# A change to a kernel

A Trainium2 kernel in Tile. Each change is traced through the code before it is run; then its result is given, and at the end why.

## The inputs

From the reference program:

~~~python
D_MODEL = 1024
BATCH = 1
SEQ = 256
DEPTH = 1
N_MEM = 256
D_FF = 2816
NORM_EPS = 1e-6
NEG_INF = -1e30
FORCE_SCORE = 1e4
NSA_HEADS = 8
NSA_GROUPS = 2
NSA_HPG = NSA_HEADS // NSA_GROUPS
NSA_HEAD_DIM = 64
CMP_BLOCK = 32
CMP_STRIDE = 16
CMP_HIDDEN = 256
SEL_BLOCK = 64
SEL_TOPK = 16
WINDOW = 512
WIN_QBLOCK = 128
SEL_QCHUNK = 16
REL_BUCKETS = 32
REL_MAX_DIST = 128
DN_HEADS = 4
DN_HEAD_DIM = 128
DN_CONV = 4
DN_CHUNK = 64
X_HEADS = 4
X_HEAD_DIM = 128
N_BRANCH = 3
NSA_Q = NSA_HEADS * NSA_HEAD_DIM
NSA_KV = NSA_GROUPS * NSA_HEAD_DIM
DN_W = DN_HEADS * DN_HEAD_DIM
X_W = X_HEADS * X_HEAD_DIM
IN_SPLITS = (NSA_Q, 6 * NSA_KV, 3 * NSA_HEADS, 3 * DN_W, DN_HEADS, DN_HEADS, DN_W, X_W)
IN_WIDTH = NSA_Q + 6 * NSA_KV + 3 * NSA_HEADS + 3 * DN_W + 2 * DN_HEADS + DN_W + X_W
DEPTH_2 = 2
D_CONV = D_MODEL // 2
D_POOL = D_MODEL // 2
CONV_K = 31
POOL_WINDOWS = (2, 4, 8, 16)
N_POOL_GROUPS = len(POOL_WINDOWS)
POOL_GROUP = D_POOL // N_POOL_GROUPS
N_BRANCHES = 2
def setup_inputs(seed=0):
    out = dict(first_inputs(seed))
    for name, value in second_inputs(seed + 1).items():
        if name != "x":
            out[name + "_2"] = value
    return out
def setup_inputs(seed=0):
    import zlib
    import numpy as np
    out = dict(_drawn_inputs(seed))
    spreads = {}
    factors = {'ffn1_pre_norm': 2.872,
     'ffn1_post_norm': 4.124,
     'cmp_pos_k': 8.0,
     'dn_out_norm': 3.703,
     'mem_norm': 8.0,
     'mix_post_norm': 4.019,
     'ffn2_pre_norm': 4.852,
     'ffn2_post_norm': 6.469,
     'mixer_norm_g_2': 5.493,
     'b_ada_2': 3.068,
     'conv_b_2': 8.0,
     'conv_ln_g_2': 8.0,
     'conv_ln_b_2': 8.0,
     'b_conv_out_2': 8.0,
     'pool_scale_2': 3.626,
     'ffn_norm_g_2': 3.329,
     'b_router_group_2': 8.0,
     'b_router_expert_2': 8.0}
    for name, (base, spread) in spreads.items():
        noise = np.random.default_rng([zlib.crc32(name.encode()), seed]).standard_normal(out[name].shape)
        drawn = base * np.exp(spread * noise) if base else spread * noise
        out[name] = jnp.asarray(drawn.astype(out[name].dtype))
    for name, factor in factors.items():
        out[name] = (out[name] * factor).astype(out[name].dtype)
    return out
~~~

## The kernel

This version passes the check below. Parts that the changes do not touch are left out, as marked.

~~~python
import numpy as np
from contextlib import ExitStack
import concourse.bass as bass
import concourse.bacc as bacc
import concourse.tile as tile
from concourse import mybir
from concourse.bass_utils import run_bass_kernel_spmd
F32 = mybir.dt.float32
F32R = mybir.dt.float32r
AF = mybir.ActivationFunctionType
ALU = mybir.AluOpType
AX = mybir.AxisListType
PSUM = bass.MemoryType.PSUM
T = 256
KD = 8
# ... lines 16 to 30 left out
class Packer:
    def __init__(self):
        self.parts = []
        self.off = {}
        self.width = 0
# ... lines 36 to 40 left out
        self.off[name] = (self.width, arr.shape[1])
# ... lines 42 to 44 left out
        return np.ascontiguousarray(np.concatenate(self.parts, 1).astype(np.float32, copy=False))
def pack_ffn(w_gate, w_up, w_down):
    wg = np.asarray(w_gate)
    both = np.concatenate([wg, np.asarray(w_up)], 1)
    nh = wg.shape[1] // 128
# ... lines 50 to 63 left out
    same = (i[:, None] // 64) == (i[None, :] // 64)
# ... lines 65 to 88 left out
W_IN_DN = 1304
def pack(inp):
    I = {n: np.asarray(v) for n, v in inp.items()}
    g = {n: Packer() for n in ("base", "mix", "l2")}
    base, mix = g["base"], g["mix"]
# ... lines 94 to 105 left out
    dn = W_IN_DN
# ... lines 107 to 119 left out
    wp = w[:, cols]
    d["win"] = blocks(wp, order_nk(KD, wp.shape[1] // 128))
    tk = np.concatenate([np.arange(512 + 3 * 128, 512 + 4 * 128), np.arange(512 + 5 * 128, 512 + 6 * 128),
# ... lines 123 to 129 left out
    for n in ("nsa", "dn", "mem"):
        wb = I["w_branch_" + n][0]
        if n == "nsa":
            perm = np.concatenate([np.concatenate([np.arange(c * 64, c * 64 + 64), np.arange((4 + c) * 64, (4 + c) * 64 + 64)]) for c in range(4)])
            wb = wb[perm]
# ... lines 135 to 163 left out
    for l in range(2):
# ... lines 165 to 180 left out
        d[f"ppw{l}"] = np.ascontiguousarray(pw.reshape(128, 1024))
# ... lines 182 to 184 left out
        d[f"edn{l}"] = np.ascontiguousarray(q("w_expert_down").reshape(32, 2, 128, 1024).transpose(0, 2, 1, 3).reshape(32, 128, 2048))
    for n, p in g.items():
# ... lines 187 to 193 stand in the diff
        self.cp = es.enter_context(tc.tile_pool(name="const", bufs=1))
        self.ring = es.enter_context(tc.tile_pool(name="ring", bufs=ring))
# ... lines 196 to 201 stand in the diff
        self.load_consts("base", self.cp)
        zf = self.ring.tile([128, 2048], F32, name="zf", tag="raw")[:, 0:512]
        nc.vector.memset(zf, 0.0)
        self.zr = self.cp.tile([128, 512], F32R, name="zr")
        nc.vector.tensor_copy(self.zr, zf)
    def load_consts(self, grp, pool):
        w = sum(x[1] for x in self.off[grp].values())
        t = pool.tile([128, w], F32, name="c_" + grp, bufs=1)
# ... lines 210 to 219 stand in the diff
    S = C
    def load(self, ap, w=2048):
        pools = self.rings
        self.turn = (self.turn + 1) % sum(b for _, b in pools)
        i = self.turn
        for pool, b in pools:
            if i < b:
                break
            i -= b
# ... lines 229 to 254 stand in the diff
        nc.vector.tensor_tensor(lo, src, hi.bitcast(F32), ALU.subtract)
    def rsq(self, ss_ps, n, name):
        nc = self.nc
        s = self.t1([128, T], name + "s")
        r = self.wk.tile([128, T], F32, name=name, tag="rr", bufs=1)
        nc.scalar.activation(s, ss_ps, AF.Sqrt, bias=self.C("eps"), scale=1.0 / n)
        nc.vector.reciprocal(r, s)
        return r
    def sumsq(self, chunks, name):
        nc = self.nc
        ss = self.psw([128, T], name=name)
        n = len(chunks)
        for k, c in enumerate(chunks):
            sq = self.t1([128, T], "sq")
            nc.scalar.activation(sq, c, AF.Square)
            nc.tensor.matmul(ss, lhsT=self.C("ones"), rhs=sq, start=k == 0, stop=k == n - 1)
        return ss
    def normed(self, x, gain, name):
        nc = self.nc
        r = self.rsq(self.sumsq([x[:, k, :] for k in range(KD)], name + "ss"), 1024, name + "r")
        uh = self.b1.tile([128, KD, T], F32R, name="uh", tag="uh")
        ul = self.b1.tile([128, KD, T], F32R, name="ul", tag="ul")
        for k in range(KD):
            u = self.t1([128, T], "u")
# ... lines 279 to 305 stand in the diff
        NH = a[name + "_gu"].shape[0]
        self.zero_banks(acc)
        def down(jj, acts):
            w = self.wslot(a[name + "_dn"][jj])
            for n in range(KD):
                for i in range(2):
                    j = 2 * jj + i
                    out = acc[n // 2][:, n % 2, :]
                    self.mm3(out, w, i * KD + n, acts[i], 0, False, j == NH - 1 and n % 2 == 1)
        pend = None
        acts = []
        for j in range(NH):
            w = self.wslot(a[name + "_gu"][j])
            g = self.psw([128, 2, T], name="gu")
            for half in range(2):
                for k in range(KD):
                    self.mm3(g[:, half, :], w, half * KD + k, u, k, k == 0, k == KD - 1)
            sg = self.t1([128, T], "sg")
            nc.scalar.activation(sg, g[:, 0, :], AF.Silu)
            ac = self.t1([128, T], "ac")
            nc.vector.tensor_tensor(ac, sg, g[:, 1, :], ALU.mult)
            ah = self.wk.tile([128, 1, T], F32R, name="ah", tag="ah", bufs=5)
# ... lines 328 to 379 stand in the diff
        return self.wk.tile(shape, dt, name=name, tag="t2", bufs=self.n2)
    def t1(self, shape, name, dt=F32):
        return self.wk.tile(shape, dt, name=name, tag="t1", bufs=self.n1)
    def tr(self, out, in_, ident=None):
        n = in_.shape[0]
# ... lines 385 to 393 stand in the diff
        u = self.normed(x, "mix_pre_norm", "mp")
        uh, ul = u
# ... lines 396 to 417 stand in the diff
        sg = small([128, 2, 28], "sgate")
# ... lines 419 to 421 left out
        nc.vector.tensor_tensor(z, gab[:, :, 24:28], C("dtb").unsqueeze(1).to_broadcast([128, 2, 4]), ALU.add)
# ... lines 423 to 447 left out
        def wchunk(ci, name):
            sl = ci // 2
# ... lines 450 to 456 left out
        for ci in range(12):
# ... lines 458 to 486 left out
        for tt in range(2):
# ... lines 488 to 501 left out
        for tt in range(2):
# ... lines 503 to 510 left out
        for tt in range(2):
            tk = slice(tt * 128, tt * 128 + 128)
            pk = self.pc([128, 4, 128], "pk")
# ... lines 514 to 518 left out
            pv = self.pc([128, 4, 128], "pv")
# ... lines 520 to 559 left out
        for s in (2, 4, 8, 16, 32):
            for tt in range(2):
# ... lines 562 to 566 left out
                pt = self.pc([128, 4, 128], "pt")
# ... lines 568 to 576 left out
        for tt in range(2):
# ... lines 578 to 631 left out
        dnh, dnl = self.t4([128, 4, T], "dnh", F32R), self.t4([128, 4, T], "dnl", F32R)
# ... lines 633 to 635 left out
        for h2 in range(2):
            rb = self.pc([128, 2, T], "rbo")
            for j in range(2):
                h = h2 * 2 + j
                nc.tensor.matmul(rb[:, j, :], lhsT=C("ident")[0:4, h:h + 1].to_broadcast([4, 128]), rhs=ro, start=True, stop=True)
# ... lines 641 to 665 stand in the diff
                    pr_ = slice(par * 64, par * 64 + 64)
                    for hf in range(2):
                        src = ps[pr_, hf * 16:hf * 16 + 240].rearrange("p (c j r) -> p j c r", c=15, j=8, r=2)[:, :, :, par]
# ... lines 669 to 675 stand in the diff
            tt_ = self.t1([30, 256], "cth")
# ... lines 677 to 712 stand in the diff
                                 rhs=kcz.rearrange("p a b -> p (a b)"), start=True, stop=True)
        for tt in range(2):
            nb = (7, 15)[tt]
            o0 = (159, 31)[tt]
            lg = Pc[:, tt, :, :, 0:nb]
# ... lines 718 to 721 left out
            nc.vector.tensor_tensor(lg, lg, mx.unsqueeze(3).to_broadcast([128, 4, 2, nb]), ALU.subtract)
# ... lines 723 to 726 left out
            nc.vector.tensor_tensor(sm, sm, sg[:, tt, 0:8].rearrange("p (a c) -> p c a", a=2), ALU.mult)
# ... lines 728 to 742 stand in the diff
                    for g in range(2):
                        nc.vector.tensor_tensor(Pv[0][:, :, g, :], pl[0][:, :, g, :],
                                                Tb[g][:, c:c + 1, 128:256].to_broadcast([128, 2, 128]), ALU.add)
# ... lines 746 to 752 stand in the diff
                        Pg.append([P2[b_][:, g, :] for g in range(2)])
# ... lines 754 to 760 left out
                for b_, g in grp:
                    nc.scalar.activation(Pg[b_][g], Pg[b_][g], AF.Exp, bias=mx[:, b_, g:g + 1], accum_out=sm[:, b_, g:g + 1])
                nc.vector.reciprocal(sm, sm)
                nc.vector.tensor_tensor(sm, sm, sg[:, tt, 8:24].rearrange("p (b a c) -> p b a c", b=2, a=2)[:, :, :, c], ALU.mult)
                for b_, g in grp:
                    nc.gpsimd.tensor_scalar(Pg[b_][g], Pg[b_][g], sm[:, b_, g:g + 1], None, ALU.mult)
                nkt = tt + 1
# ... lines 768 to 855 stand in the diff
            h_, l_ = mgh[ci // 4][:, ci % 4, :], mgl[ci // 4][:, ci % 4, :]
            nc.scalar.mul(h_, mg[ci], 0.5)
            nc.vector.scalar_tensor_tensor(l_, mg[ci], 0.5, h_.bitcast(F32), ALU.mult, ALU.subtract)
        hs = []
        for sl in range(4):
            w = self.wslot(a["wout"][sl])
            ps = self.pc([128, 2, T], "ho")
            for i in range(2):
# ... lines 864 to 895 stand in the diff
        sh = C(f"mod{l}")[:, which * 24:which * 24 + 8]
        for k in range(KD):
            u = self.t1([128, T], "u")
            nc.vector.scalar_tensor_tensor(u, x[:, k, :], C(f"modA{l}", which * 8 + k), r, ALU.mult, ALU.mult)
# ... lines 900 to 907 stand in the diff
        ul = wk.tile([128, KD, T], F32R, name="ul", tag="ul", bufs=1)
        for k, z, sh in self.modnorm(x, l, 0):
            nc.scalar.activation(uh[:, k, :], z, AF.Identity, bias=sh)
            nc.vector.scalar_tensor_tensor(ul[:, k, :], z, sh, uh[:, k, :].bitcast(F32), ALU.add, ALU.subtract)
        u = (uh, ul)
        slots = {}
        def chunk(ci, name):
            if ci // 2 not in slots:
                slots[ci // 2] = self.wslot(a[f"pin{l}"][ci // 2])
            ps = self.psw([128, T], name)
            self.dense(slots[ci // 2], (ci % 2) * KD, u, ps)
            return ps
# ... lines 920 to 925 stand in the diff
            nc.scalar.activation(t, pg, AF.Tanh, scale=0.5)
# ... lines 927 to 935 stand in the diff
            ps = chunk(8 + g, "pool")
            up = wk.tile([128, 16 + T], F32, name="up", tag="up", bufs=3)
            nc.gpsimd.memset(up[:, 0:16], 0.0)
            nc.scalar.copy(up[:, 16:], ps)
# ... lines 940 to 945 left out
            m = self.t1([128, T], "pm")
            nc.gpsimd.tensor_tensor(m[:, 0:16], s[:, 16:32], C("icount")[:, g * 16:g * 16 + 16], ALU.mult)
# ... lines 948 to 959 stand in the diff
            self.mm3(ps, wp, ci, (plh, pll), ci // 2, True, True)
            y = self.t1([128, T], "yb")
            nc.scalar.activation(y, ps, AF.Copy, scale=C(f"pool_scale{l}", ci))
            g = gt[8 + ci]
            nc.vector.scalar_tensor_tensor(g, g, 1.0, y, ALU.add, ALU.mult)
        ps = self.psw([128, T], "mu")
# ... lines 966 to 976 left out
        mh = wk.tile([128, KD, T], F32R, name="mh", tag="uh", bufs=1)
        ml = wk.tile([128, KD, T], F32R, name="ml", tag="ul", bufs=1)
        for sl in range(2):
            w = self.wslot(a[f"pco{l}"][sl])
            for i in range(4):
                ci = sl * 4 + i
# ... lines 983 to 991 left out
        for sl in range(4):
            w = self.wslot(a[f"pout{l}"][sl])
            for i in range(2):
                n = sl * 2 + i
                ps = self.psw([128, T], "xo")
                self.dense(w, i * KD, (mh, ml), ps)
# ... lines 998 to 1003 stand in the diff
        nc, a, C, wk = self.nc, self.a, self.C, self.wk
        def sm(shape, name):
            return wk.tile(shape, F32, name=name, bufs=1)
# ... lines 1007 to 1011 left out
        pl = self.psw([128, 2, 36], "rl")
        for tt in range(2):
# ... lines 1014 to 1018 left out
        for tt in range(2):
# ... lines 1020 to 1037 left out
        def first(out, v, m, n):
            tie = C(f"tie{n}").unsqueeze(1).to_broadcast([128, 2, n])
            t = sm([128, 2, n], f"fi{self.uid}")
            t2 = sm([128, 2], f"fj{self.uid}")
# ... lines 1042 to 1050 left out
        pr = sm([128, 2, 4, 8], "pr")
# ... lines 1052 to 1060 left out
        m2 = sm([128, 2], "m2")
# ... lines 1062 to 1064 left out
        e2 = sm([128, 2], "e2")
# ... lines 1066 to 1078 left out
        pk = self.psw([128, 2, 32], "rank")
# ... lines 1080 to 1102 left out
        acc = self.accs()
# ... lines 1104 to 1120 left out
        def up(p):
# ... lines 1122 to 1124 left out
            pt = self.psw([128, 256 + 4], "sT")
# ... lines 1126 to 1131 left out
            ST = wk.tile([128, T], F32R, name="ST", tag="ST", bufs=3)
# ... lines 1133 to 1136 left out
            ws = [[self.load(a[f"egu{l}"][2 * p + e, hf]) for hf in range(2)] for e in range(2)]
# ... lines 1138 to 1147 left out
        def dn(p, ST, cw, ac):
            wd = [self.load(a[f"edn{l}"][2 * p + e]) for e in range(2)]
            pt = self.psw([128, 2, 128], "aT")
# ... lines 1151 to 1218 left out
    def final(self, x, out):
        nc, C = self.nc, self.C
        with ExitStack() as es:
            self.phase("final", es)
            r = self.rsq(self.sumsq([x[:, k, :] for k in range(KD)], "fss"), 1024, "fr")
# ... lines 1224 to 1226 left out
            nc.sync.dma_start(out, o)
# ... lines 1228 to 1239 stand in the diff
        B = Body(tc, a, off, es)
        x = B.keep.tile([128, KD, T], F32, name="x")
# ... lines 1242 to 1253 stand in the diff
    d, off = pack(inputs)
    nc = bacc.Bacc("TRN2", target_bir_lowering=False, num_devices=1)
    arrays, aps = {}, {}
    for n, arr in d.items():
        arrays[f"in_{n}_dram"] = arr
        aps[n] = nc.dram_tensor(f"in_{n}_dram", arr.shape, mybir.dt.from_np(arr.dtype), kind="ExternalInput").ap()
# ... lines 1260 to 1265 left out
~~~

## The check

Each version is built for the chip and then run in the instruction-level simulator with its race detector on. The run must end, and the outputs must be finite and agree with the reference within bounds. A version can fail by a data race, a semaphore race, a deadlock, NaN or inf, wrong values, a read of memory that it has not written, or a refusal by the build. The simulator fills memory that was never written with NaN and refuses most reads of bytes that still belong to an earlier tile. Tile gives a tile its slot at its first write; tiles of one tag take their slots in the order in which the code first writes them, while other ready work may be reordered; a deadlock over slots is found when the kernel is built.

## Change 1, to the kernel above

~~~diff
--- before.py
+++ after.py
@@ -187,7 +187,7 @@
         d["c_" + n] = p.array()
     return d, {n: p.off for n, p in g.items()}
 class Body:
-    def __init__(self, tc, a, off, es, ring=4, hl=2):
+    def __init__(self, tc, a, off, es, ring=4, hl=3):
         self.tc, self.nc, self.a, self.off = tc, tc.nc, a, off
         nc = tc.nc
         self.es = es
@@ -196,6 +196,7 @@
         self.rings = [(self.ring, ring)]
         self.turn = 0
         self.nhl = hl
+        self.loeng = nc.vector
         self.keep = es.enter_context(tc.tile_pool(name="keep", bufs=1))
         self.dram = es.enter_context(tc.tile_pool(name="dram", bufs=1, space=bass.MemoryType.DRAM))
         self.tiles = {}
@@ -210,10 +211,11 @@
         self.nc.scalar.dma_start(t, self.a["c_" + grp])
         for n, (o, ww) in self.off[grp].items():
             self.tiles[n] = t[:, o:o + ww]
-    def phase(self, name, es, n1=6):
+    def phase(self, name, es, n1=6, nw=4):
         self.wk = es.enter_context(self.tc.tile_pool(name=name, bufs=2, reuse_waits="tile"))
         self.ps = es.enter_context(self.tc.tile_pool(name=name + "ps", bufs=1, space=PSUM, reuse_waits="tile"))
         self.n1 = n1
+        self.nw = nw
     def C(self, name, i=None, n=1):
         t = self.tiles[name]
         return t if i is None else t[:, i:i + n]
@@ -229,26 +231,42 @@
         t = pool.tile([128, 2048], F32, name="raw", tag="raw")
         self.nc.sync.dma_start(t[:, 0:w], ap)
         return t
-    def split(self, raw, w=2048):
+    def split(self, raw, w=2048, eng=None):
         nc = self.nc
-        hi = self.wk.tile([128, 2048], F32R, name="hi", tag="hi", bufs=self.nhl)
-        lo = self.wk.tile([128, 2048], F32R, name="lo", tag="lo", bufs=self.nhl)
-        nc.scalar.copy(hi[:, 0:w], raw[:, 0:w])
-        nc.vector.tensor_tensor(lo[:, 0:w], raw[:, 0:w], hi[:, 0:w].bitcast(F32), ALU.subtract)
-        return hi, lo
-    def wslot(self, ap):
-        return self.split(self.load(ap))
+        eng = eng or self.loeng
+        parts = []
+        hw = w // 2
+        for i in range(2):
+            hi = self.wk.tile([128, 1024], F32R, name="hi", tag="hi", bufs=self.nhl)
+            lo = self.wk.tile([128, 1024], F32R, name="lo", tag="lo", bufs=self.nhl)
+            src = raw[:, i * hw:(i + 1) * hw]
+            nc.scalar.copy(hi[:, 0:hw], src)
+            eng.tensor_tensor(lo[:, 0:hw], src, hi[:, 0:hw].bitcast(F32), ALU.subtract)
+            parts.append((hi, lo))
+        return parts
+    def wslot(self, ap, eng=None):
+        return self.split(self.load(ap), eng=eng)
     def mm3(self, out, w, b, x, k, start, stop):
+        nc = self.nc
+        hi, lo = w[b // 8]
+        b = b % 8
+        xh, xl = x
+        wh, wl = hi[:, b * 128:(b + 1) * 128], lo[:, b * 128:(b + 1) * 128]
+        nc.tensor.matmul(out, lhsT=wh, rhs=xh[:, k, :], start=start, stop=False)
+        nc.tensor.matmul(out, lhsT=wh, rhs=xl[:, k, :], start=False, stop=False)
+        nc.tensor.matmul(out, lhsT=wl, rhs=xh[:, k, :], start=False, stop=stop)
+    def mm3t(self, out, w, k, n, x, tt, start, stop):
         nc = self.nc
         hi, lo = w
         xh, xl = x
-        wh, wl = hi[:, b * 128:(b + 1) * 128], lo[:, b * 128:(b + 1) * 128]
-        r = nc.tensor.matmul(out, lhsT=wh, rhs=xh[:, k, :], start=start, stop=False)
-        nc.tensor.matmul(out, lhsT=wh, rhs=xl[:, k, :], start=False, stop=False)
-        nc.tensor.matmul(out, lhsT=wl, rhs=xh[:, k, :], start=False, stop=stop)
-        return r
-    def psw(self, shape, name="w", dt=F32, bufs=4):
-        return self.ps.tile(shape, dt, name=name, tag="w", bufs=bufs)
+        tk = slice(tt * 128, tt * 128 + 128)
+        c = slice(k[1] * n, k[1] * n + n)
+        k = k[0]
+        nc.tensor.matmul(out, lhsT=xh[:, k, tk], rhs=hi[:, c], start=start, stop=False)
+        nc.tensor.matmul(out, lhsT=xh[:, k, tk], rhs=lo[:, c], start=False, stop=False)
+        nc.tensor.matmul(out, lhsT=xl[:, k, tk], rhs=hi[:, c], start=False, stop=stop)
+    def psw(self, shape, name="w", dt=F32):
+        return self.ps.tile(shape, dt, name=name, tag="w", bufs=self.nw)
     def xsplit(self, src, hi, lo):
         nc = self.nc
         nc.scalar.copy(hi, src)
@@ -279,27 +297,30 @@
             nc.vector.scalar_tensor_tensor(u, x[:, k, :], self.S(gain, k), r, ALU.mult, ALU.mult)
             self.xsplit(u, uh[:, k, :], ul[:, k, :])
         return uh, ul
-    def postnorm(self, x, h, gain, coef, name):
+    def postnorm(self, x, h, gain, name):
         nc = self.nc
         r = self.rsq(self.sumsq(h, name + "ss"), 1024, name + "r")
         for k in range(KD):
             t = self.t1([128, T], "t")
             nc.vector.scalar_tensor_tensor(t, h[k], self.S(gain, k), r, ALU.mult, ALU.mult)
-            if coef != 1.0:
-                nc.vector.scalar_tensor_tensor(x[:, k, :], t, coef, x[:, k, :], ALU.mult, ALU.add)
-            else:
-                nc.gpsimd.tensor_tensor(x[:, k, :], t, x[:, k, :], ALU.add)
+            (nc.vector if k % 3 == 2 else nc.gpsimd).tensor_tensor(x[:, k, :], t, x[:, k, :], ALU.add)
+    def half(self, name):
+        t = self.keep.tile([128, KD], F32, name="half_" + name)
+        self.nc.vector.tensor_scalar(t, self.C(name), 0.5, None, ALU.mult)
+        self.tiles["half_" + name] = t
+        return "half_" + name
     def accs(self):
         return [self.ps.tile([128, 2, T], F32, name=f"acc{i}", tag=f"acc{i}") for i in range(4)]
     def zero_banks(self, acc):
         for t in acc:
             self.nc.tensor.matmul(t.rearrange("p a b -> p (a b)"), lhsT=self.zr[:, 0:128], rhs=self.zr,
                                   start=True, stop=False)
-    def ffn(self, x, name):
+    def ffn(self, x, name, side=None, extra=8):
         with ExitStack() as es:
+            self.extra_ring(es, extra)
             self.phase(name, es)
-            self.ffn_body(x, name)
-    def ffn_body(self, x, name):
+            self.ffn_body(x, name, side)
+    def ffn_body(self, x, name, side, mid=None):
         nc, a = self.nc, self.a
         u = self.normed(x, name + "_pre_norm", name + "p")
         acc = self.accs()
@@ -328,52 +349,64 @@
             al = self.wk.tile([128, 1, T], F32R, name="al", tag="al", bufs=5)
             self.xsplit(ac, ah[:, 0, :], al[:, 0, :])
             acts.append((ah, al))
+            if side is not None:
+                next(side, None)
+                if j % 8 == 7:
+                    next(side, None)
             if pend is not None:
                 down(*pend)
                 pend = None
             if j % 2:
                 pend = (j // 2, acts)
                 acts = []
+            if j == 3 and mid:
+                mid()
         down(*pend)
+        for _ in side or ():
+            pass
         h = [acc[n // 2][:, n % 2, :] for n in range(KD)]
-        self.postnorm(x, h, name + "_post_norm", 0.5, name + "q")
+        self.postnorm(x, h, self.half(name + "_post_norm"), name + "q")
     def dense(self, w, b0, x, out, kn=KD):
         for k in range(kn):
             self.mm3(out, w, b0 + k, x, k, k == 0, k == kn - 1)
+    def mem_norm(self, es):
+        nc, a = self.nc, self.a
+        p = es.enter_context(self.tc.tile_pool(name="memx", bufs=1, reuse_waits="tile"))
+        m = p.tile([128, KD, T], F32, name="memx")
+        nc.scalar.dma_start(m, a["memT"])
+        r = self.rsq(self.sumsq([m[:, k, :] for k in range(KD)], "mss"), 1024, "mr")
+        mh = p.tile([128, KD, T], F32R, name="mh")
+        ml = p.tile([128, KD, T], F32R, name="ml")
+        for k in range(KD):
+            u = self.t1([128, T], "u")
+            nc.vector.scalar_tensor_tensor(u, m[:, k, :], self.C("mem_norm", k), r, ALU.mult, ALU.mult)
+            self.xsplit(u, mh[:, k, :], ml[:, k, :])
+        self.memn = (mh, ml)
     def mem_kv(self):
         nc, a = self.nc, self.a
-        with ExitStack() as es:
-            self.phase("memkv", es)
-            m = self.wk.tile([128, KD, T], F32, name="memx", bufs=1)
-            nc.scalar.dma_start(m, a["memT"])
-            r = self.rsq(self.sumsq([m[:, k, :] for k in range(KD)], "mss"), 1024, "mr")
-            mh = self.wk.tile([128, KD, T], F32R, name="mh", bufs=1)
-            ml = self.wk.tile([128, KD, T], F32R, name="ml", bufs=1)
-            for k in range(KD):
-                u = self.t1([128, T], "u")
-                nc.vector.scalar_tensor_tensor(u, m[:, k, :], self.C("mem_norm", k), r, ALU.mult, ALU.mult)
-                self.xsplit(u, mh[:, k, :], ml[:, k, :])
-            self.mK = self.b1.tile([128, 4, T], F32, name="mK")
-            self.mV = self.b1.tile([128, 2, 512], F32, name="mV")
-            for sl in range(2):
-                w = self.wslot(a["memk"][sl])
-                for i in range(2):
-                    ps = self.psw([128, T], name="mk")
-                    self.dense(w, i * KD, (mh, ml), ps)
-                    nc.scalar.copy(self.mK[:, sl * 2 + i, :], ps)
-            ws = [self.wslot(a["memv"][sl]) for sl in range(2)]
+        self.mK = self.b1.tile([128, 4, T], F32, name="mK")
+        self.mV = self.b1.tile([128, 2, 512], F32, name="mV")
+        for sl in range(2):
+            w = self.wslot(a["memk"][sl])
+            for i in range(2):
+                ps = self.psw([128, T], name="mk")
+                self.dense(w, i * KD, self.memn, ps)
+                nc.scalar.copy(self.mK[:, sl * 2 + i, :], ps)
+        ws = [self.wslot(a["memv"][sl]) for sl in range(2)]
+        ps = [self.psw([128, 512], name="mv") for _ in range(2)]
+        for k in range(KD):
             for tt in range(2):
-                ps = self.psw([128, 512], name="mv")
-                for k in range(KD):
-                    hi, lo = ws[k // 4]
-                    c = slice((k % 4) * 512, (k % 4) * 512 + 512)
-                    tk = slice(tt * 128, tt * 128 + 128)
-                    nc.tensor.matmul(ps, lhsT=mh[:, k, tk], rhs=hi[:, c], start=k == 0, stop=False)
-                    nc.tensor.matmul(ps, lhsT=mh[:, k, tk], rhs=lo[:, c], start=False, stop=False)
-                    nc.tensor.matmul(ps, lhsT=ml[:, k, tk], rhs=hi[:, c], start=False, stop=k == KD - 1)
-                nc.scalar.copy(self.mV[:, tt, :], ps)
+                self.mm3t(ps[tt], ws[k // 4][(k % 4) // 2], (k, k % 2), 512, self.memn, tt, k == 0, k == KD - 1)
+        for tt in range(2):
+            nc.scalar.copy(self.mV[:, tt, :], ps[tt])
     def pc(self, shape, name, dt=F32):
-        return self.ps.tile(shape, dt, name=name, tag="c", bufs=4)
+        return self.ps.tile(shape, dt, name=name, tag="c", bufs=3)
+    def pn(self, shape, name, dt=F32):
+        return self.ps.tile(shape, dt, name=name, tag="n", bufs=2)
+    def m4(self, shape, name, dt=F32):
+        return self.wk.tile(shape, dt, name=name, tag="m4", bufs=6)
+    def m2(self, shape, name, dt=F32):
+        return self.wk.tile(shape, dt, name=name, tag="m2", bufs=4)
     def t4(self, shape, name, dt=F32):
         return self.wk.tile(shape, dt, name=name, tag="t4", bufs=self.n4)
     def t2(self, shape, name, dt=F32):
@@ -385,9 +418,9 @@
         self.nc.tensor.transpose(out, in_, self.C("ident")[0:n, 0:n])
     def mixer(self, x, dbg=None):
         with ExitStack() as es:
-            self.phase("mixer", es)
+            self.phase("mixer", es, nw=3)
             self.load_consts("mix", self.wk)
-            self.n4, self.n2, self.n1 = 11, 8, 7
+            self.n4, self.n2, self.n1 = 8, 8, 6
             self.mixer_body(x, dbg)
     def mixer_body(self, x, dbg):
         nc, a, C = self.nc, self.a, self.C
@@ -396,22 +429,16 @@
         wk = self.wk
         def small(shape, name):
             return wk.tile(shape, F32, name=name, bufs=1)
-        ws = []
-        for s in range(2):
-            ws.append(self.split(self.load(a["wtok"][s], 1152), 1152))
+        ws = [self.split(self.load(a["wtok"][s], 1152), 1152) for s in range(2)]
         V = small([128, 2, 256], "V")
         gab = small([128, 2, 32], "gab")
+        ps = [self.psw([128, 288], name="tok") for _ in range(2)]
+        for k in range(KD):
+            for tt in range(2):
+                self.mm3t(ps[tt], ws[k // 4][(k % 4) // 2], (k, k % 2), 288, u, tt, k == 0, k == KD - 1)
         for tt in range(2):
-            ps = self.psw([128, 288], name="tok")
-            tk = slice(tt * 128, tt * 128 + 128)
-            for k in range(KD):
-                hi, lo = ws[k // 4]
-                c = slice((k % 4) * 288, (k % 4) * 288 + 288)
-                nc.tensor.matmul(ps, lhsT=uh[:, k, tk], rhs=hi[:, c], start=k == 0, stop=False)
-                nc.tensor.matmul(ps, lhsT=uh[:, k, tk], rhs=lo[:, c], start=False, stop=False)
-                nc.tensor.matmul(ps, lhsT=ul[:, k, tk], rhs=hi[:, c], start=False, stop=k == KD - 1)
-            nc.vector.tensor_copy(gab[:, tt, :], ps[:, 256:288])
-            nc.scalar.copy(V[:, tt, :], ps[:, 0:256])
+            nc.vector.tensor_copy(gab[:, tt, :], ps[tt][:, 256:288])
+            nc.scalar.copy(V[:, tt, :], ps[tt][:, 0:256])
         th = small([128, 2, 28], "th")
         nc.scalar.activation(th[:, :, 0:24], gab[:, :, 0:24], AF.Tanh, scale=0.5)
         nc.scalar.activation(th[:, :, 24:28], gab[:, :, 28:32], AF.Tanh, scale=0.5)
@@ -641,25 +668,25 @@
             tgt = z4[:, h2 * 2:h2 * 2 + 2, :]
             nc.vector.tensor_tensor(tgt, tgt, rb, ALU.mult)
             self.xsplit(tgt, dnh[:, h2 * 2:h2 * 2 + 2, :], dnl[:, h2 * 2:h2 * 2 + 2, :])
-        pr = self.pc([8, 384], "prel")
+        pr = self.pn([8, 384], "prel")
         nc.tensor.matmul(pr, lhsT=C("rel")[0:33, :], rhs=C("onehot")[0:33, :], start=True, stop=True)
         relr = small([8, 384], "relr")
         nc.vector.tensor_copy(relr, pr)
         dr = self.dram.tile([8, 384], F32, name="reld")
         nc.scalar.dma_start(dr, relr)
-        Tb = [self.t4([128, 4, 256], "Tb") for _ in range(2)]
+        Tb = [self.m4([128, 4, 256], "Tb") for _ in range(2)]
         for h2 in range(4):
-            G = self.t2([128, 2, 256], "G")
+            G = self.m2([128, 2, 256], "G")
             dap = dr[:, :]
             nc.scalar.dma_start(G, bass.AP(tensor=dap.tensor, offset=dap.offset + h2 * 768, ap=[[1, 128], [384, 2], [1, 256]]))
-            pf = self.pc([128, 512], "pf")
+            pf = self.pn([128, 512], "pf")
             nc.tensor.matmul(pf, lhsT=C("flip"), rhs=G.rearrange("p a b -> p (a b)"), start=True, stop=True)
             nc.scalar.copy(Tb[h2 // 2][:, (h2 % 2) * 2:(h2 % 2) * 2 + 2, :], pf.rearrange("p (a b) -> p a b", a=2))
         kcz = small([128, 2, 15], "kcz")
         nc.vector.memset(kcz, 0.0)
         vc = small([15, 2, 64], "vc")
         for vi, n in enumerate("kv"):
-            F = self.wk.tile([128, 16, 2, 15], F32, name="F", tag="F", bufs=2)
+            F = self.wk.tile([128, 16, 2, 15], F32, name="F", tag="F", bufs=1)
             for g in range(2):
                 ps = wchunk(12 + vi * 2 + g, "cmp")
                 for par in range(2):
@@ -669,7 +696,7 @@
                         pos = C("pos" + n)[pr_, hf * 8:hf * 8 + 8].unsqueeze(2).to_broadcast([64, 8, 15])
                         nc.vector.tensor_tensor(F[pr_, hf * 8:hf * 8 + 8, g, :], src, pos, ALU.add)
             w1 = [self.load(a["cw1" + n][i]) for i in range(2)]
-            ph = self.pc([30, 256], "ph")
+            ph = self.pn([30, 256], "ph")
             for j in range(16):
                 nc.tensor.matmul(ph, lhsT=F[:, j].rearrange("p g c -> p (g c)"), rhs=w1[j // 8][:, (j % 8) * 256:(j % 8) * 256 + 256],
                                  start=j == 0, stop=j == 15)
@@ -677,36 +704,36 @@
             nc.scalar.activation(tt_, ph, AF.Tanh, scale=0.5)
             hid = self.t1([30, 256], "hid")
             nc.vector.scalar_tensor_tensor(hid, tt_, 1.0, ph, ALU.add, ALU.mult)
-            pT = self.pc([128, 2, 30], "phT")
+            pT = self.pn([128, 2, 30], "phT")
             for kk in range(2):
                 self.tr(pT[:, kk, :], hid[:, kk * 128:kk * 128 + 128])
             hT = self.t1([128, 2, 30], "hT")
             nc.vector.tensor_scalar(hT, pT, 0.5, None, ALU.mult)
             if n == "k":
-                pk = self.pc([128, 30], "pkc")
+                pk = self.pn([128, 30], "pkc")
                 for kk in range(2):
                     nc.tensor.matmul(pk, lhsT=C("cw2k")[:, kk * 128:kk * 128 + 128], rhs=hT[:, kk, :], start=kk == 0, stop=kk == 1)
                 nc.vector.tensor_copy(kcz[0:64, 0, :], pk[0:64, 0:15])
                 nc.vector.tensor_copy(kcz[64:128, 1, :], pk[64:128, 15:30])
             else:
-                pv = self.pc([15, 2, 64], "pvc")
+                pv = self.pn([15, 2, 64], "pvc")
                 for g in range(2):
                     for kk in range(2):
                         nc.tensor.matmul(pv[:, g, :], lhsT=hT[:, kk, g * 15:g * 15 + 15], rhs=C("cw2v")[:, kk * 64:kk * 64 + 64],
                                          start=kk == 0, stop=kk == 1)
                 nc.vector.tensor_copy(vc, pv)
-        kz = self.t4([128, 2, 2, T], "kz")
+        kz = self.m4([128, 2, 2, T], "kz")
         nc.gpsimd.memset(kz, 0.0)
         for br_ in range(2):
             ps = wchunk(16 + br_, "ksw")
             nc.scalar.copy(kz[0:64, br_, 0, :], ps[0:64, :])
             nc.scalar.copy(kz[64:128, br_, 1, :], ps[64:128, :])
-        qT = self.t4([128, 4, T], "qT")
+        qT = self.m4([128, 4, T], "qT")
         for c in range(4):
             ps = wchunk(18 + c, "qc")
             nc.scalar.mul(qT[:, c, :], ps, 0.125)
-        plc = self.pc([128, 2, 4, 2, 15], "plc")
-        Pc = self.t2([128, 2, 4, 2, 15], "Pc")
+        plc = self.pn([128, 2, 4, 2, 15], "plc")
+        Pc = self.m2([128, 2, 4, 2, 15], "Pc")
         for tt in range(2):
             for c in range(4):
                 nc.tensor.matmul(plc[:, tt, c].rearrange("p a b -> p (a b)"), lhsT=qT[:, c, tt * 128:tt * 128 + 128],
@@ -728,15 +755,15 @@
             if tt == 0:
                 nc.vector.tensor_scalar(sm, sm, C("hasblk"), None, ALU.mult)
             nc.vector.tensor_tensor(lg, lg, sm.unsqueeze(3).to_broadcast([128, 4, 2, nb]), ALU.mult)
-        nh, nl = self.t4([128, 4, T], "nh", F32R), self.t4([128, 4, T], "nl", F32R)
+        nh, nl = self.m4([128, 4, T], "nh", F32R), self.m4([128, 4, T], "nl", F32R)
         for c in range(4):
-            po = self.pc([128, T], "po")
+            po = self.pn([128, T], "po")
             for tt in range(2):
                 nk = (tt + 1) * 128
-                P2 = [self.t2([128, 2, 256], "P2") for _ in range(2 if tt else 1)]
+                P2 = [self.m2([128, 2, 256], "P2") for _ in range(2 if tt else 1)]
                 grp = [(b_, g) for b_ in range(2) for g in range(2)]
                 if tt == 0:
-                    pl = [self.pc([128, 2, 2, 128], "pl")]
+                    pl = [self.pn([128, 2, 2, 128], "pl")]
                     nc.tensor.matmul(pl[0], lhsT=qT[:, c, 0:128], rhs=kz[:, :, :, 0:128], start=True, stop=True)
                     Pv = [P2[0].rearrange("p a (b k) -> p a b k", b=2)]
                     Pg = [[Pv[0][:, b_, g, :] for g in range(2)] for b_ in range(2)]
@@ -746,7 +773,7 @@
                 else:
                     pl, Pg = [], []
                     for b_ in range(2):
-                        p_ = self.pc([128, 2, 256], "pl")
+                        p_ = self.pn([128, 2, 256], "pl")
                         nc.tensor.matmul(p_, lhsT=qT[:, c, 128:256], rhs=kz[:, b_], start=True, stop=True)
                         for g in range(2):
                             nc.vector.tensor_tensor(P2[b_][:, g, :], p_[:, g, :], Tb[g][:, c, :], ALU.add)
@@ -768,88 +795,79 @@
                 nb = (7, 15)[tt]
                 PT = []
                 for kt in range(nkt):
-                    pT = self.pc([128, 2, 2, 128], "pT")
+                    pT = self.pn([128, 2, 2, 128], "pT")
                     for b_, g in grp:
                         self.tr(pT[:, b_, g, :], Pg[b_][g][:, kt * 128:kt * 128 + 128])
-                    t = self.t2([128, 2, 2, 128], "PT")
+                    t = self.m2([128, 2, 2, 128], "PT")
                     (nc.scalar.copy if kt else nc.vector.tensor_copy)(t, pT)
                     PT.append(t)
-                pcT = self.pc([15, 2, 128], "pcT")
+                pcT = self.pn([15, 2, 128], "pcT")
                 for g in range(2):
                     self.tr(pcT[0:nb, g, :], Pc[:, tt, c, g, 0:nb])
                 PcT = self.t1([15, 2, 128], "PcT")
                 nc.scalar.copy(PcT[0:nb], pcT[0:nb])
+                o_ = [po[g * 64:g * 64 + 64, tt * 128:tt * 128 + 128] for g in range(2)]
                 for g in range(2):
-                    o_ = po[g * 64:g * 64 + 64, tt * 128:tt * 128 + 128]
-                    nc.tensor.matmul(o_, lhsT=vc[0:nb, g, :], rhs=PcT[0:nb, g, :], start=True, stop=False)
-                    for kt in range(nkt):
-                        for b_ in range(2):
-                            nc.tensor.matmul(o_, lhsT=V[:, kt, b_ * 128 + g * 64:b_ * 128 + g * 64 + 64], rhs=PT[kt][:, b_, g, :],
+                    nc.tensor.matmul(o_[g], lhsT=vc[0:nb, g, :], rhs=PcT[0:nb, g, :], start=True, stop=False)
+                for kt in range(nkt):
+                    for b_ in range(2):
+                        for g in range(2):
+                            nc.tensor.matmul(o_[g], lhsT=V[:, kt, b_ * 128 + g * 64:b_ * 128 + g * 64 + 64], rhs=PT[kt][:, b_, g, :],
                                              start=False, stop=kt == nkt - 1 and b_ == 1)
             self.xsplit(po, nh[:, c, :], nl[:, c, :])
         if dbg:
             dbg("oN", nh.bitcast(F32))
             dbg("oD", dnh.bitcast(F32))
-        mh, ml = self.t4([128, 4, T], "mh", F32R), self.t4([128, 4, T], "ml", F32R)
+        mh, ml = self.m4([128, 4, T], "mh", F32R), self.m4([128, 4, T], "ml", F32R)
         for h in range(4):
             ps = wchunk(22 + h, "mq")
             qm = self.t1([128, T], "qm")
             nc.scalar.copy(qm, ps)
-            pl = self.pc([128, 2, 256], "plm")
+            pl = self.pn([128, 2, 256], "plm")
             for tt in range(2):
                 nc.tensor.matmul(pl[:, tt, :], lhsT=qm[:, tt * 128:tt * 128 + 128], rhs=self.mK[:, h, :], start=True, stop=True)
             mx = self.wk.tile([128, 2], F32, name="mmx", tag="mmx", bufs=2)
             sm = self.wk.tile([128, 2], F32, name="msm", tag="msm", bufs=2)
             nc.vector.tensor_reduce(mx, pl, AX.X, ALU.max, negate=True)
             nc.vector.tensor_scalar(mx, mx, DN_SCALE, None, ALU.mult)
-            P = self.t2([128, 2, 256], "Pm")
+            P = self.m2([128, 2, 256], "Pm")
             for tt in range(2):
                 nc.scalar.activation(P[:, tt, :], pl[:, tt, :], AF.Exp, bias=mx[:, tt:tt + 1], scale=DN_SCALE, accum_out=sm[:, tt:tt + 1])
             nc.vector.reciprocal(sm, sm)
             for tt in range(2):
                 nc.vector.tensor_scalar(P[:, tt, :], P[:, tt, :], sm[:, tt:tt + 1], None, ALU.mult)
-            pT = self.pc([128, 2, 256], "pTm")
+            pT = self.pn([128, 2, 256], "pTm")
             for kt in range(2):
                 for tt in range(2):
                     self.tr(pT[:, kt, tt * 128:tt * 128 + 128], P[:, tt, kt * 128:kt * 128 + 128])
-            PT = self.t2([128, 2, 256], "PTm")
+            PT = self.m2([128, 2, 256], "PTm")
             nc.vector.tensor_copy(PT, pT)
-            po = self.pc([128, T], "pom")
+            po = self.pn([128, T], "pom")
             for kt in range(2):
                 nc.tensor.matmul(po, lhsT=self.mV[:, kt, h * 128:h * 128 + 128], rhs=PT[:, kt, :], start=kt == 0, stop=kt == 1)
             self.xsplit(po, mh[:, h, :], ml[:, h, :])
         if dbg:
             dbg("oM", mh.bitcast(F32))
-        gt = {}
-        def gates(bi):
-            for sl in range(bi * 4, bi * 4 + 4):
-                w = self.wslot(a["wbg"][sl])
-                for i in range(2):
-                    ci = sl * 2 + i
-                    ps = self.psw([128, T], name="bg")
-                    self.dense(w, i * KD, u, ps)
-                    t = wk.tile([128, T], F32, name="gt", tag="gt", bufs=17)
-                    nc.scalar.activation(t, ps, AF.Tanh, scale=0.5)
-                    gt[ci] = t
-        gates(0)
-        gates(2)
         mg = [None] * KD
         for n, bi, xs in (("nsa", 0, (nh, nl)), ("mem", 2, (mh, ml)), ("dn", 1, (dnh, dnl))):
-            if bi == 1:
-                gates(1)
             for sl in range(2):
-                w = self.wslot(a["wb_" + n][sl])
+                wb = self.wslot(a["wb_" + n][sl])
                 for i in range(4):
                     ci = sl * 4 + i
+                    if i % 2 == 0:
+                        w = self.wslot(a["wbg"][bi * 4 + ci // 2])
+                    ps = self.psw([128, T], name="bg")
+                    self.dense(w, (i % 2) * KD, u, ps)
+                    t = self.t1([128, T], "gt")
+                    nc.scalar.activation(t, ps, AF.Tanh, scale=0.5)
                     ps = self.psw([128, T], name="br")
-                    self.dense(w, i * 4, xs, ps, 4)
-                    g = gt[bi * 8 + ci]
-                    nc.vector.scalar_tensor_tensor(g, g, 1.0, ps, ALU.add, ALU.mult)
-                    if bi == 2:
-                        nc.gpsimd.tensor_tensor(g, g, gt[ci], ALU.add)
-                    if bi == 1:
-                        nc.vector.tensor_tensor(g, g, gt[16 + ci], ALU.add)
-                        mg[ci] = g
+                    self.dense(wb, i * 4, xs, ps, 4)
+                    if bi == 0:
+                        mg[ci] = wk.tile([128, T], F32, name="mg", tag="mg", bufs=8)
+                        nc.vector.scalar_tensor_tensor(mg[ci], t, 1.0, ps, ALU.add, ALU.mult)
+                    else:
+                        nc.vector.scalar_tensor_tensor(t, t, 1.0, ps, ALU.add, ALU.mult)
+                        nc.gpsimd.tensor_tensor(mg[ci], mg[ci], t, ALU.add)
         mgh = [self.t4([128, 4, T], "mgh", F32R) for _ in range(2)]
         mgl = [self.t4([128, 4, T], "mgl", F32R) for _ in range(2)]
         for ci in range(KD):
@@ -864,32 +882,38 @@
                 for k in range(KD):
                     self.mm3(ps[:, i, :], w, i * KD + k, (mgh[k // 4], mgl[k // 4]), k % 4, k == 0, k == KD - 1)
                 hs.append(ps[:, i, :])
-        self.postnorm(x, hs, "mix_post_norm", 1.0, "mq")
+        self.postnorm(x, hs, "mix_post_norm", "mq")
     def ada(self, l):
         nc, a, C = self.nc, self.a, self.C
-        with ExitStack() as es:
-            self.phase(f"ada{l}", es)
-            ca = self.wk.tile([128, KD], F32, name="ca", bufs=1)
-            nc.scalar.activation(ca, C("c"), AF.Silu)
-            mod = self.keep.tile([128, 48], F32, name=f"mod{l}")
-            for r in range(3):
-                ps = self.psw([128, 512], "ada")
-                for k in range(KD):
-                    w = self.load(a[f"ada{l}"][r * KD + k])
-                    for b in range(4):
-                        nc.tensor.matmul(ps[b * 32:b * 32 + 32], lhsT=ca[:, k:k + 1].to_broadcast([128, 32]),
-                                         rhs=w[:, b * 512:b * 512 + 512], start=k == 0, stop=k == KD - 1)
-                row = self.wk.tile([128, 512], F32, name="row", tag="row")
-                nc.scalar.copy(row, ps)
-                pt = self.psw([128, 4, 128], "adat")
-                for j in range(4):
-                    self.tr(pt[:, j, :], row[:, j * 128:j * 128 + 128])
-                nc.vector.tensor_copy(mod[:, r * 16:r * 16 + 16].rearrange("p (b j) -> p j b", j=4), pt[:, :, 0:128:32])
-            nc.vector.tensor_tensor(mod, mod, C(f"b_ada{l}"), ALU.add)
-            A = self.keep.tile([128, 16], F32, name=f"modA{l}")
-            nc.vector.scalar_tensor_tensor(A[:, 0:8], mod[:, 8:16], 1.0, C(f"mixer_norm_g{l}"), ALU.add, ALU.mult)
-            nc.vector.scalar_tensor_tensor(A[:, 8:16], mod[:, 32:40], 1.0, C(f"ffn_norm_g{l}"), ALU.add, ALU.mult)
-            self.tiles[f"mod{l}"], self.tiles[f"modA{l}"] = mod, A
+        ca = self.keep.tile([128, KD], F32, name=f"ca{l}")
+        nc.scalar.activation(ca, C("c"), AF.Silu)
+        mod = self.keep.tile([128, 48], F32, name=f"mod{l}")
+        for r in range(3):
+            ps = self.psw([128, 512], "ada")
+            for k in range(KD):
+                w = self.load(a[f"ada{l}"][r * KD + k])
+                for b in range(4):
+                    nc.tensor.matmul(ps[b * 32:b * 32 + 32], lhsT=ca[:, k:k + 1].to_broadcast([128, 32]),
+                                     rhs=w[:, b * 512:b * 512 + 512], start=k == 0, stop=k == KD - 1)
+                if k < KD - 1:
+                    yield
+            row = self.wk.tile([128, 512], F32, name="row", tag="row", bufs=1)
+            nc.scalar.copy(row, ps)
+            pt = self.psw([128, 4, 128], "adat")
+            for j in range(4):
+                self.tr(pt[:, j, :], row[:, j * 128:j * 128 + 128])
+            nc.vector.tensor_copy(mod[:, r * 16:r * 16 + 16].rearrange("p (b j) -> p j b", j=4), pt[:, :, 0:128:32])
+            if r == 2:
+                nc.vector.tensor_tensor(mod, mod, C(f"b_ada{l}"), ALU.add)
+                A = self.keep.tile([128, 16], F32, name=f"modA{l}")
+                nc.vector.scalar_tensor_tensor(A[:, 0:8], mod[:, 8:16], 1.0, C(f"mixer_norm_g{l}"), ALU.add, ALU.mult)
+                nc.vector.scalar_tensor_tensor(A[:, 8:16], mod[:, 32:40], 1.0, C(f"ffn_norm_g{l}"), ALU.add, ALU.mult)
+                self.tiles[f"mod{l}"], self.tiles[f"modA{l}"] = mod, A
+            yield
+    def extra_ring(self, es, n):
+        p = es.enter_context(self.tc.tile_pool(name="ringx", bufs=n, reuse_waits="tile"))
+        self.rings.append((p, n))
+        es.callback(lambda: self.rings.remove((p, n)))
     def modnorm(self, x, l, which):
         nc, C = self.nc, self.C
         r = self.rsq(self.sumsq([x[:, k, :] for k in range(KD)], "nss"), 1024, "nr")
@@ -900,8 +924,10 @@
             yield k, u, sh[:, k:k + 1]
     def mixer2(self, x, l, dbg=None):
         with ExitStack() as es:
-            self.phase(f"l{l}mix", es, n1=6)
+            self.phase(f"l{l}mix", es, n1=6, nw=8)
+            self.loeng = self.nc.gpsimd
             self.mixer2_body(x, l, dbg)
+            self.loeng = self.nc.vector
     def mixer2_body(self, x, l, dbg):
         nc, a, C, wk = self.nc, self.a, self.C, self.wk
         uh = wk.tile([128, KD, T], F32R, name="uh", tag="uh", bufs=1)
@@ -920,6 +946,14 @@
         vp = wk.tile([128, 4, 30 + T], F32, name="vp", bufs=1)
         nc.gpsimd.memset(vp[:, :, 0:30], 0.0)
         acc = wk.tile([128, 4, T], F32, name="cacc", bufs=1)
+        def conv():
+            for c in range(4):
+                nc.vector.tensor_scalar(acc[:, c, :], vp[:, c, 0:T], C(f"conv_w{l}", c * 31), C(f"conv_b{l}", c), ALU.mult, ALU.add)
+                for i in range(1, 31):
+                    nc.vector.scalar_tensor_tensor(acc[:, c, :], vp[:, c, i:i + T], C(f"conv_w{l}", c * 31 + i), acc[:, c, :], ALU.mult, ALU.add)
+                    if i % 7 == 0:
+                        yield
+        cv = conv()
         for c in range(4):
             pg = chunk(2 * c, "cg")
             t = self.t1([128, T], "t")
@@ -927,9 +961,16 @@
             nc.vector.tensor_scalar(t, t, 0.5, 0.5, ALU.mult, ALU.add)
             pa = chunk(2 * c + 1, "cap")
             nc.vector.tensor_tensor(vp[:, c, 30:], t, pa, ALU.mult)
-            nc.vector.tensor_scalar(acc[:, c, :], vp[:, c, 0:T], C(f"conv_w{l}", c * 31), C(f"conv_b{l}", c), ALU.mult, ALU.add)
-            for i in range(1, 31):
-                nc.vector.scalar_tensor_tensor(acc[:, c, :], vp[:, c, i:i + T], C(f"conv_w{l}", c * 31 + i), acc[:, c, :], ALU.mult, ALU.add)
+            next(cv)
+        gt = []
+        for ci in range(16):
+            ps = chunk(12 + ci, "gate")
+            t = wk.tile([128, T], F32, name="gt", tag="gt", bufs=16)
+            nc.scalar.activation(t, ps, AF.Tanh, scale=0.5)
+            gt.append(t)
+            next(cv, None)
+        for _ in cv:
+            pass
         plh = wk.tile([128, 4, T], F32R, name="plh", tag="plh", bufs=1)
         pll = wk.tile([128, 4, T], F32R, name="pll", tag="pll", bufs=1)
         for g in range(4):
@@ -948,12 +989,6 @@
             nc.gpsimd.tensor_tensor(m[:, 0:16], m[:, 0:16], up[:, 16:32], ALU.subtract)
             nc.vector.scalar_tensor_tensor(m[:, 16:], s[:, 32:], 1.0 / (2 << g), up[:, 32:], ALU.mult, ALU.subtract)
             self.xsplit(m, plh[:, g, :], pll[:, g, :])
-        gt = []
-        for ci in range(16):
-            ps = chunk(12 + ci, "gate")
-            t = wk.tile([128, T], F32, name="gt", tag="gt", bufs=16)
-            nc.scalar.activation(t, ps, AF.Tanh, scale=0.5)
-            gt.append(t)
         wp = self.split(self.load(a[f"ppw{l}"], 1024), 1024)
         for ci in range(KD):
             ps = self.psw([128, T], "yb")
@@ -998,6 +1033,7 @@
                 nc.vector.scalar_tensor_tensor(x[:, n, :], ps, C(f"mod{l}", 16 + n), x[:, n, :], ALU.mult, ALU.add)
     def moe(self, x, l, dbg=None):
         with ExitStack() as es:
+            self.extra_ring(es, 2)
             self.phase(f"l{l}moe", es, n1=4)
             self.moe_body(x, l, dbg)
     def moe_body(self, x, l, dbg):
@@ -1228,12 +1264,10 @@
     def layers(self, x, dbg=None, ls=(0, 1), extra=8):
         with ExitStack() as es:
             self.load_consts("l2", es.enter_context(self.tc.tile_pool(name="l2c", bufs=1, reuse_waits="tile")))
-            p = es.enter_context(self.tc.tile_pool(name="ring2", bufs=extra, reuse_waits="tile"))
-            self.rings.append((p, extra))
+            self.extra_ring(es, extra)
             for l in ls:
                 self.mixer2(x, l, dbg)
                 self.moe(x, l, dbg)
-            self.rings.pop()
 def body(tc, a, off, out):
     nc = tc.nc
     with ExitStack() as es:
@@ -1242,12 +1276,13 @@
         nc.scalar.dma_start(x, a["xT"])
         with ExitStack() as e1:
             B.b1 = e1.enter_context(tc.tile_pool(name="b1", bufs=1))
-            B.ffn(x, "ffn1")
-            B.mem_kv()
-            B.ada(0)
+            with ExitStack() as e2:
+                B.extra_ring(e2, 6)
+                B.phase("ffn1", e2)
+                B.ffn_body(x, "ffn1", B.ada(0), lambda: B.mem_norm(e2))
+                B.mem_kv()
             B.mixer(x)
-            B.ada(1)
-            B.ffn(x, "ffn2")
+            B.ffn(x, "ffn2", B.ada(1))
         B.layers(x)
         B.final(x, out)
 def kernel(**inputs):
~~~

### Trace

1. The hunks, in order.
 - `Body.__init__`: `hl=3`, new `self.loeng`.
 - `phase`: new `nw`, the number of slots of PSUM tag "w".
 - `split`/`wslot`/`mm3`: one [128,2048] pair becomes two [128,1024] pairs (tags "hi", "lo"); new `mm3t`; `psw` uses `self.nw`.
 - `postnorm`/`half`: the factor 0.5 moves into a keep tile; adds go to vector or gpsimd.
 - `ffn`/`ffn_body`: an extra ring, a side generator, a `mid` call.
 - `mem_norm`, `mem_kv`: split in two; tiles memx, mh, ml.
 - `pc` from 4 to 3 slots; new `pn` (PSUM tag "n", 2), `m4` (6), `m2` (4).
 - `mixer`: nw=3, n4=8, n1=6; k-outer token matmuls; many tiles move to `pn`/`m4`/`m2`; F to 1 slot; gates interleaved with branches, new tag "mg".
 - `ada` becomes a generator; `extra_ring` is new.
 - `mixer2`: nw=8, `loeng` = gpsimd, the convolution as a generator, gates moved earlier.
 - `moe`, `layers`, `body`: rings and phase order.

2. PSUM bank totals, at 2 KiB per bank and 8 banks. FFN: four `acc` tags plus four "w" is 8. Mixer: three "w", three "c", two "n" is 8. Mixer2: eight "w". MoE: 4 plus 4. The totals fit, so `pc` had to give up one slot to make room for "n"; whether three are enough is taken up in step 8.

3. Side generator in the FFN. `ada` holds one "w" bank from k=0 to k=7 while `gu` tiles come and go; three slots remain, and `gu` needs one at a time. Could the held tile block them? Each `gu` is released after `sg` and `ac` are computed, independently of `ada`, and slots come from a free pool. The four matmuls per k write `ps[b * 32:b * 32 + 32]`, one quadrant each, so each `start` clears only its own quadrant, as the Trainium skill's PSUM page describes. Yields: 3 × 8 = 24. Calls of `next`: with D_FF = 2816, NH = 22, plus extras at j=7 and j=15, also 24, and `for _ in side or ()` drains the rest. `mod0` is complete before `mixer2`. Closed.

4. `hi`/`lo` with three slots. `mem_kv` keeps two wslots, so four `hi` tiles: h0..h3. Does h3 wait for ever? h0 is read at k=0,1 only: `ws[k // 4][(k % 4) // 2]` gives part 0 for both. With k outermost, those matmuls for both tt need nothing from h3. They run, h0 is freed, h3 is written. The `wtok` loop has the same form; its width 1152 gives hw=576, two blocks of 288, matched by `c = slice(k[1] * n, ...)`. In the branch loop, wb takes two and w takes two; the fourth waits on w's first part, whose last reader is the gate at even i, needing only that part. Closed.

5. The new tags. `m4`: Tb, Tb, kz, qT, nh, nl fill six; mh and ml come after the last reads of Tb, kz and qT. `m2` at tt=1: Pc stays live, P2 takes two, PT[0] one; PT[1] is first written after the last transposes of P2, so a slot frees. `pn`: `po` is first written after pcT at tt=0 and then holds one slot; pl, pT, pcT pass one at a time through the other, each with readers that need no later tile of the tag. Closed.

6. Engine legality. `loeng` on gpsimd subtracts `raw` and `hi`, both SBUF. In `postnorm` gpsimd reads `t` and `x`, SBUF. The gpsimd add takes `mg[ci]` and `t`, SBUF. No PSUM operand reaches gpsimd. `half_` tiles are registered in `self.tiles` before `self.S(gain, k)` looks them up.

7. `mm3` against every width of `split`. For width 2048, a part holds 8 blocks, and `hi, lo = w[b // 8]` matches. But `wp = self.split(self.load(a[f"ppw{l}"], 1024), 1024)` has hw=512: part 0 gets raw columns 0:512 in hi columns 0:512, and part 1 gets raw 512:1024 in its own columns 0:512. The readers use b=ci, 0..7. For ci=0..3, columns 0:512 of part 0 are right. For ci=4, `4 // 8` is 0, so part 0 is chosen and columns 512:640 are read. No line writes columns 512:1024 of that tile. Tag "hi" reuses slots, so these bytes belong to an earlier tile. This is a real fault, met in the first `mixer2` when the simulator reaches it.

8. `pc` with three slots. The end of the mixer runs `for sl in range(4)` with `ps = self.pc([128, 2, T], "ho")` and `hs.append(ps[:, i, :])`. Each is 2 × 256 × 4 = 2048 bytes, one bank. How many must be live together?
 - sl=0,1,2 take the three slots of tag "c", once earlier "c" tiles are released.
 - sl=3 needs a fourth, so its first matmul waits until one of the first three is released.
 - Readers of ho0: in `sumsq`, `nc.scalar.activation(sq, c, AF.Square)`; and in `postnorm`, `nc.vector.scalar_tensor_tensor(t, h[k], self.S(gain, k), r, ALU.mult, ALU.mult)`.
 - That second reader needs `r = self.rsq(self.sumsq(h, name + "ss"), ...)`, which accumulates over all eight chunks, `stop=k == n - 1`.
 - Chunks 6 and 7 are `hs[6]`, `hs[7]`, the two halves of ho3.
 
 So ho3 waits for the release of ho0, ho1 or ho2; each release waits for a read using `r`; `r` waits for ho3. With the old `bufs=4` all four fitted.

9. Can reordering break this cycle? The lines between allocation and `postnorm` are printed: no copy of `ps` to SBUF, only the `mm3` calls and the append. The free "w" and "n" banks cannot serve, since slots are per tag. Every edge is a data dependence or a slot release, so no schedule escapes it.

10. Other places. The hidden delta-net lines also use `pc`, but the verdict does not rest on them. Two live pools named "ringx" exist during `moe`; the Trainium skill does not say anything about pool names, and nothing here needs it. SBUF totals cannot be formed without the constant widths.

11. Weighing. Two faults are certain: the cycle over the "c" slots in step 8, and the unwritten half of part 0 in step 7. The first is a slot deadlock, found when the kernel is built; the second needs a run in the simulator, which is not reached. The forecast is a deadlock at build over tag "c" at the fourth `ho` tile.

Verdict before the run: it deadlocks (chance of passing: 2 in 100).

### Result

The version deadlocked.

~~~text
DeadlockException: Deadlock detected!
Tile ho_6556 (needed by I-6557, InstMatmult from kernel.py::255) is waiting for a slot of tag 'c' of pool 'mixerps' (bufs=3); all of that tag's slots are held by ho_6379, ho_6438, ho_6497.
Tile raw_7225 (needed by I-7226, InstDMACopy from kernel.py::232) is waiting for a slot of tag 'raw' (without tag= or offset=, a tile's tag is its name) of pool 'ring' (bufs=4); all of that tag's slots are held by raw_6740, raw_6811, raw_6817, raw_7167.
If the tiles on a line above must be live at the same time, raise bufs= for their tag or give some of them another tag.
  line 1296, in kernel: with tile.TileContext(nc) as tc:
~~~

## Trying a fix

Step 8 holds: `ho_6556` is the fourth tile, and `ho_6379`, `ho_6438`, `ho_6497` hold tag 'c' at bufs=3. A fourth idle bank must come from tag "n", since PSUM is full. Step 7's fault also holds, so the `wp` reader must choose parts by `ci // 4`.

~~~diff
--- before.py
+++ after.py
@@ -878,5 +878,5 @@
         for sl in range(4):
             w = self.wslot(a["wout"][sl])
-            ps = self.pc([128, 2, T], "ho")
+            ps = (self.pn if sl == 3 else self.pc)([128, 2, T], "ho")
             for i in range(2):
                 for k in range(KD):
@@ -993,5 +993,5 @@
         for ci in range(KD):
             ps = self.psw([128, T], "yb")
-            self.mm3(ps, wp, ci, (plh, pll), ci // 2, True, True)
+            self.mm3(ps, wp[ci // 4:], ci % 4, (plh, pll), ci // 2, True, True)
             y = self.t1([128, T], "yb")
             nc.scalar.activation(y, ps, AF.Copy, scale=C(f"pool_scale{l}", ci))
~~~

Three `ho` tiles fit tag "c"; the fourth takes one of two "n" banks, whose last tile `pom` is read before the output projection, so the cycle is gone and PSUM stays at eight banks. `wp[ci // 4:]` makes `w[0]` the right half, with `ci % 4` inside its 512 written columns. The remaining risk is in `mixer2` and `moe`, which no run has reached: left-out users of `split`, and two pools named "ringx". That risk is moderate. Chance of passing: 82 in 100.

The patched version passed the check.

The run passes, which confirms that the four `ho` tiles now have slots; the patched version was not run on a chip. The patch cures the cycle and gives up no part of the change. "must come from tag "n"" is false: "w" has three slots, and `postnorm` takes only one there, for `ss`. The `wp` edit mends step 7's read by the code, but no run tested it alone. `mm3` still assumes eight blocks per part.

## Why change 1 failed

Tiles of one tag that must be live together need as many slots, or their release waits on itself. The rule comes from the code and the message. Before the change, `tag="c", bufs=4` protected these lines.

The message's line on tag 'raw' is likely a consequence: the raw tiles named have higher ids than the waiting `ho` tile, so they are likely loads for later work stuck behind it.

On a chip. The build stops while the instructions are being ordered, so no program exists and nothing reaches a chip.

The trace in hindsight. Step 8 decided it, and the message confirms its count. Step 9 rightly found no copy out of PSUM before `postnorm`.

Recounted: banks 4 + 4 and 3 + 3 + 2, `ada` yields 24, `next` calls 22 + 2. Step 7's read of columns 512:640 agrees with the code, but no run showed it: the build stopped first, and the patched version mends both faults at once. Step 10 left the delta-net `pc` lines and the SBUF total open because lines are left out; the patched version passes with both as they stand.

To carry over. When a tag's `bufs` is lowered, or more of its tiles are held at once, count the tiles of that tag that must be live together. A list held across a reduction over all of it, such as `hs` in `postnorm`, is one case: the slots must cover every tile of the list that has that tag.
